# A change to a kernel

A Trainium2 kernel in Tile. Each change is traced through the code before it is run; then its result is given, and at the end why.

## The inputs

From the reference program:

~~~python
D_MODEL = 1024
BATCH = 1
SEQ = 512
DEPTH = 2
GRID_W = 64
CTX_LEN = 256
N_MIXERS = 4
D_FF = -(-8 * D_MODEL // (3 * 256)) * 256
DEEPNORM_ALPHA = (2 * DEPTH) ** 0.25
DEEPNORM_BETA = (8 * DEPTH) ** -0.25
LN_EPS = 1e-5
RMS_EPS = 1e-6
ROPE_BASE = 10000.0
CHUNK = 64
NEG_INF = -1e30
RET_HEADS = 4
RET_DK = D_MODEL // RET_HEADS
RET_DV = 2 * RET_DK
NA_HEADS = 16
NA_DH = D_MODEL // NA_HEADS
NA_WIN_ROWS = 8
NA_WIN_COLS = 16
NA_QBLOCK_W = 16
NA_BAND_W = NA_QBLOCK_W + NA_WIN_COLS
MLA_HEADS = 16
MLA_NOPE = 64
MLA_ROPE = 32
MLA_V = 64
MLA_Q_LORA = 512
MLA_KV_LORA = 256
MLA_QBLOCK = 128
HG_EXPAND = 128
HG_HEADS = D_MODEL // HG_EXPAND
HG_DI = D_MODEL // HG_HEADS
HG_FDIM = HG_HEADS * HG_EXPAND
DEPTH_2 = 1
HEAD_DIM = 64
SCALE = HEAD_DIM ** -0.5
NEG_INF_2 = -1e30
EPS = 1e-6
A_GROUPS = ((128, 1), (512, 4), (2048, 16))
A_HEADS_PER_GROUP = 4
A_HEADS = A_HEADS_PER_GROUP * len(A_GROUPS)
A_WIDTH = A_HEADS * HEAD_DIM
A_OUT = A_HEADS_PER_GROUP * HEAD_DIM
def setup_inputs(seed=0):
    out = dict(first_inputs(seed))
    for name, value in second_inputs(seed + 1).items():
        if name != "x":
            out[name + "_2"] = value
    return out
def setup_inputs(seed=0):
    import zlib
    import numpy as np
    out = dict(_drawn_inputs(seed))
    spreads = {}
    factors = {'ada_b': 4.115, 'na_rpb': 64.0, 'lru_ba_2': 46.386, 'lru_bx_2': 23.389}
    for name, (base, spread) in spreads.items():
        noise = np.random.default_rng([zlib.crc32(name.encode()), seed]).standard_normal(out[name].shape)
        drawn = base * np.exp(spread * noise) if base else spread * noise
        out[name] = jnp.asarray(drawn.astype(out[name].dtype))
    for name, factor in factors.items():
        out[name] = (out[name] * factor).astype(out[name].dtype)
    return out
~~~

## The kernel

This version passes the check below. Parts that the changes do not touch are left out, as marked.

~~~python
import math
from contextlib import ExitStack
import numpy as np
import concourse.bacc as bacc
import concourse.bass as bass
import concourse.tile as tile
from concourse import mybir
from concourse.bass_utils import run_bass_kernel_spmd
F32, F32R, I32 = mybir.dt.float32, mybir.dt.float32r, mybir.dt.int32
AF, ALU = mybir.ActivationFunctionType, mybir.AluOpType
AX = mybir.AxisListType.X
PSUM = bass.MemoryType.PSUM
ALPHA = float(np.float32(4 ** 0.25))
NEG = -1e30
NSLOT = 76
WB = 3
RB = 3
NF = 22
GROUP_BACK = (128, 512, 2048)
GROUP_DIL = (1, 4, 16)
class Nul:
    def __getattr__(self, n):
        return self
    def __call__(self, *a, **k):
        return self
    def __getitem__(self, k):
        return self
NUL = Nul()
class Acts:
    def __init__(self):
        self.lat, self.ctx = {}, {}
    def ap(self, k, hl, part, c0, c1):
        if part == "l":
            return self.lat[k, hl][:, c0:c1]
        o = (k % 2) * 256
        return self.ctx[k // 2, hl][:, o + c0:o + c1]
class Stream:
    def __init__(self, nc, pool, io, order):
        self.nc, self.pool, self.io, self.order = nc, pool, io, order
        self.rec = []
        self.d = self.e = self.f = self.p = 0
        self.raw, self.hl = {}, {}
    def src(self, i):
        name, j = self.order[i]
        return self.io["w_" + name][j]
    def load(self):
        t = self.pool.tile([128, 1024], F32, name="raw", tag="raw", bufs=RB)
        self.nc.sync.dma_start(t, self.src(self.d))
        self.raw[self.d] = t
        self.d += 1
    def pump(self):
        if self.order is None:
            return
        n = len(self.order)
        while self.d < n and self.d - self.e < RB:
            self.load()
        while self.e < n and self.e - self.f < WB:
            raw = self.raw.pop(self.e)
            h = self.pool.tile([128, 1024], F32R, name="wh", tag="wh", bufs=WB)
            l = self.pool.tile([128, 1024], F32R, name="wl", tag="wl", bufs=WB)
            self.nc.scalar.activation(h, raw, AF.Copy)
            self.nc.vector.tensor_tensor(l, raw, h, op=ALU.subtract)
            self.hl[self.e] = (h, l)
            self.e += 1
            if self.d < n:
                self.load()
    def get(self, name, j):
        if self.order is None:
            self.rec.append((name, j))
            return NUL, NUL
        assert self.order[self.p] == (name, j)
        if self.p not in self.hl:
            self.pump()
        self.p += 1
        return self.hl.pop(self.p - 1)
    def done(self, n=1):
        self.f += n
        self.pump()
def interleave(a, na, b, nb):
    ia = ib = 0
    da = db = False
    while not (da and db):
        if db or (not da and ia * nb <= ib * na):
            try:
                next(a)
                ia += 1
            except StopIteration:
                da = True
        else:
            try:
                next(b)
                ib += 1
            except StopIteration:
                db = True
def drain(g):
    for _ in g:
        pass
def body(nc, tc, io, sp, wp, pp, dp, order, stop=None, dbg=None):
    ws = Stream(nc, wp, io, order)
    PE, ACT, DVE, POOL = nc.tensor, nc.scalar, nc.vector, nc.gpsimd
    def S(dt=F32, name="s"):
        return sp.tile([128, 512], dt, name=name, tag="s", bufs=NSLOT)
    def big(name):
        return sp.tile([128, 1584], F32, name=name, tag="big", bufs=2)
    def bank():
        return pp.tile([128, 512], F32, name="bank", tag="bank", bufs=8)
    def small(shape, name, bufs=4, dt=F32):
        return sp.tile(shape, dt, name=name, tag="sm_" + name, bufs=bufs)
    def dump(name, ap):
        if dbg is not None and order is not None and name in dbg:
            nc.sync.dma_start(dbg[name], ap)
    hooks = []
    clock = [0]
    def after(n, fn):
        hooks.append((clock[0] + n, fn))
    def tick(n=1):
        clock[0] += n
        while True:
            due = [h for h in hooks if h[0] <= clock[0]]
            if not due:
                return
            hooks.remove(due[0])
            due[0][1]()
    def flush():
        while hooks:
            hooks.pop(0)[1]()
    background = []
    def bg(n=1):
        for _ in range(n):
            while background:
                try:
                    next(background[0])
                    break
                except StopIteration:
                    background.pop(0)
    ada_done = set()
    def bg_until(*keys):
        while not all(k in ada_done for k in keys):
            bg()
    def split_psum(src, hi, lo, scale=None):
        if scale is None:
            ACT.activation(hi, src, AF.Copy)
            DVE.tensor_tensor(lo, src, hi, op=ALU.subtract)
        else:
            ACT.activation(hi, src, AF.Copy, scale=scale)
            DVE.scalar_tensor_tensor(lo, src, scale, hi, op0=ALU.mult, op1=ALU.subtract)
    def split_sb(src, hi, lo, eng=None):
        ACT.activation(hi, src, AF.Copy)
        (eng or DVE).tensor_tensor(lo, src, hi, op=ALU.subtract)
    def rsqrt(out, v):
        g = small([128, 1], "rs_g", dt=I32)
        h = small([128, 1], "rs_h")
        t = small([128, 1], "rs_t")
        DVE.tensor_scalar(g, v.bitcast(I32), -0.5, float(0x5F3759DF), op0=ALU.mult, op1=ALU.add)
        DVE.tensor_scalar(h, v, -0.5, None, op0=ALU.mult)
        y = g.bitcast(F32)
        for it in range(3):
            DVE.tensor_tensor(t, y, y, op=ALU.mult)
            DVE.tensor_tensor(t, t, h, op=ALU.mult)
            DVE.scalar_tensor_tensor(out if it == 2 else y, t, 1.5, y, op0=ALU.add, op1=ALU.mult)
    def mm3(out, a, b, start, stop):
        PE.matmul(out, a[0], b[0], start=start, stop=False)
        PE.matmul(out, a[0], b[1], start=False, stop=False)
        PE.matmul(out, a[1], b[0], start=False, stop=stop)
    kp = sp
    ident = kp.tile([128, 128], F32, name="ident", tag="ident", bufs=1)
    nc.gpsimd.dma_start(ident, io["ident"])
    NCOL = io["cols"].shape[1] if order is not None else 1
    cols = kp.tile([128, NCOL], F32, name="cols", tag="cols", bufs=1)
    nc.gpsimd.dma_start(cols, io["cols"])
    cofs = COLS
    def col(name, j=0, n=1):
        return cols[:, cofs[name] + j:cofs[name] + j + n]
    ones = kp.tile([128, 128], F32, name="ones", tag="ones", bufs=1)
    DVE.memset(ones, 1.0)
    cond = kp.tile([128, 16], F32, name="cond", tag="cond", bufs=1)
    ACT.activation(cond, col("c", 0, 16), AF.Silu)
    mcol = [[[kp.tile([128, 8], F32, name=f"mc{l}{c}{p}", tag=f"mc{l}{c}{p}", bufs=1) for p in range(2)]
             for c in range(6)] for l in range(2)]
    gate_bc = {}
    def ada_start(chunk):
        rows = [S(name="rows") for _ in range(2)]
        for g in range(2):
            ps = bank()
            for kk in range(4):
                raw = wp.tile([128, 1024], F32, name="raw", tag="raw", bufs=RB)
                nc.sync.dma_start(raw, io["w_ada"][(chunk * 2 + g) * 4 + kk])
                for j in range(2):
                    k = 2 * kk + j
                    PE.matmul(ps[0:2, :], cond[:, 2 * k:2 * k + 2], raw[:, j * 512:j * 512 + 512],
                              start=(k == 0), stop=(k == 7))
            ACT.activation(rows[g][0:2, :], ps[0:2, :], AF.Copy)
        pc = bank()
        for k in range(8):
            PE.matmul(pc[:, 2 * k:2 * k + 2], rows[k // 4][0:2, (k % 4) * 128:(k % 4) * 128 + 128],
                      ident[0:2, 0:2], start=True, stop=True)
        for p in range(2):
            DVE.tensor_tensor(mcol[0][chunk][p], pc[:, p:16:2], col("ada_b", chunk * 8, 8), op=ALU.add)
    def ada_bg(l, chunk, parts):
        acc = {(p, g): None for p in range(parts) for g in range(2)}
        for g in range(2):
            for kk in range(4):
                for j in range(2):
                    k = 2 * kk + j
                    w = S(name="aw")
                    nc.sync.dma_start(w, io["w_ada"][((l * 6 + chunk) * 2 + g) * 4 + kk][:, j * 512:j * 512 + 512])
                    yield
                    for p in range(parts):
# ... lines 209 to 214 left out
        if chunk in (2, 5):
            for p in range(parts):
                gate_bc[l, chunk, p] = []
                for g in range(2):
                    ps = bank()
                    PE.matmul(ps, ones, acc[p, g], start=True, stop=True)
                    t = S(name="gbc")
                    src = io["ada_b"][l:l + 1, chunk * 1024 + g * 512:chunk * 1024 + g * 512 + 512]
                    nc.sync.dma_start(t, src.to_broadcast([128, 512]))
                    DVE.tensor_tensor(t, ps, t, op=ALU.add)
                    gate_bc[l, chunk, p].append(t)
                    yield
        else:
            for p in range(parts):
                pc = bank()
                for k in range(8):
                    PE.matmul(pc[:, k:k + 1], acc[p, k // 4][:, (k % 4) * 128:(k % 4) * 128 + 128],
                              ones[:, 0:1], start=True, stop=True)
                DVE.tensor_tensor(mcol[l][chunk][p], pc[:, 0:8], col("ada_b", l * 48 + chunk * 8, 8), op=ALU.add)
                yield
        ada_done.add((l, chunk))
    def out_banks(parts):
        return {p: bank() for p in parts}
    def t_mm(banks, w, act, ks, kts, cut=None, wk0=0):
        h, l = w
        for k in ks:
            wa = (h[:, (k - wk0) * 128:(k - wk0) * 128 + 128], l[:, (k - wk0) * 128:(k - wk0) * 128 + 128])
            for pi, (wi, xi) in enumerate(((0, 0), (0, 1), (1, 0))):
                for p, b in banks.items():
                    c0, c1 = (0, 256 if p == "c" else 512) if cut is None else cut
                    PE.matmul(b[:, c0:c1], wa[wi], act.ap(k, xi, p, c0, c1),
                              start=(k == kts[0] and pi == 0), stop=(k == kts[-1] and pi == 2))
    def t_gemm(name, j, act, parts, kt=8):
        w = ws.get(name, j)
        banks = out_banks(parts)
        t_mm(banks, w, act, range(kt), range(kt))
        return banks
    def t_gemm_first(keys, act, segs):
        wts = [ws.get(*k) for k in keys]
        parts = []
        for s in segs:
            if s[0] not in parts:
                parts.append(s[0])
        banks = [out_banks(parts) for _ in keys]
        for part, c0, c1, pre in segs:
            if pre is not None:
                pre()
            for b, w in zip(banks, wts):
# ... lines 263 to 265 left out
    def r_mm(out, act, k, part, t0, w, o, n, start, stop):
        mm3(out, [act.ap(k, i, part, t0, t0 + 128) for i in range(2)], [w[i][:, o:o + n] for i in range(2)],
            start, stop)
    def r_sweep(name, base, nslab, act, tiles, k0=0, tail=0, on_tile=None, banks=None, fill=None, first=0,
                pre=None, width=512):
        banks = [bank() for _ in tiles] if banks is None else banks
        kps = 1024 // width
        def part_mm(i, s, w):
            part, t0 = tiles[i]
            for kk in range(kps):
                k = kps * s + kk
                r_mm(banks[i][:, 0:width], act, k0 + k, part, t0, w, kk * width, width, k == 0, k == kps * nslab - 1)
        if first:
            wts = [ws.get(name, base + s) for s in range(first)]
            for i in range(len(tiles)):
# ... lines 281 to 304 left out
    def add_gated(R, i, half, b, gate):
        if gate is None:
            DVE.tensor_tensor(R[i][half], b, R[i][half], op=ALU.add)
        else:
            t = S(name="gt")
            DVE.tensor_tensor(t, b, gate[half], op=ALU.mult)
            POOL.tensor_tensor(R[i][half], t, R[i][half], op=ALU.add)
    stats = {}
    def ln_half(R, i, half):
        if half == 0:
            stats[i] = small([128, 2, 6], "bn", bufs=8)
        DVE.bn_stats(stats[i][:, half, :], R[i][half])
    def ln_rstd(i):
        mv = small([128, 2], "mv", bufs=8)
        DVE.bn_aggr(mv, stats[i])
        v = small([128, 1], "lnv", bufs=8)
        DVE.tensor_scalar(v, mv[:, 1:2], 1e-5, None, op0=ALU.add)
        rstd = small([128, 1], "rstd", bufs=8)
        rsqrt(rstd, v)
        return mv, rstd
    def ln_norm(R, i):
        mv, rstd = ln_rstd(i)
        for half in range(2):
            DVE.tensor_scalar(R[i][half], R[i][half], mv[:, 0:1], rstd, op0=ALU.subtract, op1=ALU.mult)
    def rms_rows(R, i, n=1024):
        ss = small([128, 2], "ss", bufs=8)
        for half in range(2):
            j = S(name="sq")
            ACT.activation(j, R[i][half], AF.Square, accum_out=ss[:, half:half + 1])
        v = small([128, 1], "rv", bufs=8)
        DVE.tensor_tensor(v, ss[:, 0:1], ss[:, 1:2], op=ALU.add)
        DVE.tensor_scalar(v, v, 1.0 / n, 1e-6, op0=ALU.mult, op1=ALU.add)
        rstd = small([128, 1], "rstd", bufs=8)
        rsqrt(rstd, v)
        return rstd
    def to_T(rows, part, c0, act, G, Bc):
        for kb in range(4):
# ... lines 342 to 360 left out
            else:
                for kk in range(2):
# ... lines 363 to 369 left out
                    POOL.tensor_tensor(lo, src, hi, op=ALU.subtract)
    def bcast_row(src, scale):
        out = []
        for half in range(2):
            t = S(name="bc")
            nc.sync.dma_start(t, src[:, half * 512:half * 512 + 512].to_broadcast([128, 512]))
            if scale is not None:
                ACT.activation(t, t, AF.Copy, scale=scale)
            out.append(t)
        return out
    def affine_rows(R, i, ga, ba):
        for half in range(2):
            POOL.tensor_tensor(R[i][half], R[i][half], ga[half], op=ALU.mult)
            POOL.tensor_tensor(R[i][half], R[i][half], ba[half], op=ALU.add)
    def coef(l, ci_sc, ci_sh, p, g=None, b=None):
        G = small([128, 8], "cG", bufs=6)
        Bc = small([128, 8], "cB", bufs=6)
        DVE.tensor_scalar(G, mcol[l][ci_sc][p], 1.0, None, op0=ALU.add)
        if g is None:
            return G, mcol[l][ci_sh][p]
        DVE.tensor_tensor(Bc, G, b, op=ALU.mult)
        DVE.tensor_tensor(Bc, Bc, mcol[l][ci_sh][p], op=ALU.add)
        DVE.tensor_tensor(G, G, g, op=ALU.mult)
        return G, Bc
# ... lines 394 to 400 left out
    U = big("U")
# ... lines 402 to 405 left out
    lg = kp.tile([128, 32], F32, name="lg", tag="lg", bufs=1)
# ... lines 407 to 431 left out
    ygd = [dp.tile([6, 128, 512], F32, name=f"ygd{h}", tag=f"ygd{h}") for h in range(3)]
    def rope(b1, b2, dst):
        t = [S(name="rp") for _ in range(4)]
        DVE.tensor_tensor(t[0], b1, cosT, op=ALU.mult)
        DVE.tensor_tensor(t[1], b2, sinT, op=ALU.mult)
        DVE.tensor_tensor(t[2], b1, sinT, op=ALU.mult)
        DVE.tensor_tensor(t[3], b2, cosT, op=ALU.mult)
        POOL.tensor_tensor(t[0], t[0], t[1], op=ALU.subtract)
        POOL.tensor_tensor(t[2], t[2], t[3], op=ALU.add)
        for j in range(2):
            for hl in range(2):
                dst.lat[j, hl] = S(F32R, "qk")
            split_sb(t[2 * j], dst.lat[j, 0], dst.lat[j, 1], POOL)
# ... lines 445 to 462 left out
    def ret_v(h):
        banks = r_sweep("ret_v", h * 4, 4, aT, TL0, fill=bg)
        V = []
        for i in range(6):
            hi, lo = S(F32R, "v"), S(F32R, "v")
            split_psum(banks[i], hi, lo)
            V.append((hi, lo))
        ws.done()
        return V
    def ret_g(h):
        banks = r_sweep("ret_g", h * 4, 4, aT, TL0, fill=bg)
        out = []
        for i in range(6):
            t = S(name="g")
            ACT.activation(t, banks[i], AF.Silu)
            out.append(t)
        ws.done()
        return out
    def ret_strip(h):
# ... lines 482 to 499 left out
        ACT.activation(st, st, AF.Copy, scale=0.0625)
        return st
    def perm(ap):
        return ap.rearrange("p (r n c) -> p n r c", r=8, n=4)
    def ret_s(q, k, st):
        A = Acts()
# ... lines 506 to 531 left out
    def ret_av(A, V, g, h, sink):
        for i, (part, t0) in enumerate(TL0):
# ... lines 534 to 549 left out
            bg()
    def yg_sink(h, done):
        stage = {}
        def sink(i, part, t0, yg):
# ... lines 554 to 571 left out
    def yg_spill(h):
        def done(stage):
            for f in range(4):
                nc.gpsimd.dma_start(ygd[h][f], stage["l"][f])
            for j in range(2):
                nc.gpsimd.dma_start(ygd[h][4 + j], stage["c"][j])
        return done
    def yg_final(h, stage):
        for f in range(4):
            ygT.lat[4 * h + f, 0], ygT.lat[4 * h + f, 1] = S(F32R, "yT"), S(F32R, "yT")
            split_sb(stage["l"][f], ygT.lat[4 * h + f, 0], ygT.lat[4 * h + f, 1], POOL if f % 2 else DVE)
        for j in range(2):
            ygT.ctx[2 * h + j, 0], ygT.ctx[2 * h + j, 1] = S(F32R, "yT"), S(F32R, "yT")
            split_sb(stage["c"][j], ygT.ctx[2 * h + j, 0], ygT.ctx[2 * h + j, 1])
    def yg_reload(h):
        stage = {"l": [S(name="ygl") for _ in range(4)], "c": [S(name="ygc") for _ in range(2)]}
        for f in range(4):
            nc.sync.dma_start(stage["l"][f], ygd[h][f])
        for j in range(2):
            nc.sync.dma_start(stage["c"][j], ygd[h][4 + j])
        yg_final(h, stage)
    for h in range(4):
        q, k = ret_qk(h)
        st = ret_strip(h)
        V = ret_v(h)
        A = ret_s(q, k, st)
# ... lines 598 to 604 left out
    R = []
    for i in range(6):
        R.append([S(name="R") for _ in range(2)])
        for half in range(2):
            nc.sync.dma_start(R[i][half], io["xr"][i][:, half * 512:half * 512 + 512])
            ACT.activation(R[i][half], R[i][half], AF.Copy, scale=ALPHA)
    def bound(sweep0, sweep1, R, tiles, gates, chain, segs_T, early=True):
        n = len(tiles)
        banks = sweep0()
# ... lines 614 to 618 left out
        def on_tile(i):
            add_gated(R, i, 1, banks1[i], gates[i])
            if early:
                ln_half(R, i, 1)
            chain(i)
            if i >= 2 and i % 2 == 0:
                segs_T(i // 2 - 1)
        banks1 = [None] * n
        sweep1(on_tile, banks1)
    def lazy_banks(store, n):
        for i in range(n):
            store[i] = bank()
        return store
    bg_until((0, 2), (0, 3), (0, 4))
    gates = [gate_bc[0, 2, 1]] * 2 + [gate_bc[0, 2, 0]] * 4
    GF = [coef(0, 4, 3, p, col("ln_g", 0, 8), col("ln_b", 0, 8)) for p in range(2)]
    uT = Acts()
    def segs0(act, GB):
        def T(pair):
            if pair == 0:
                to_T([R[0], R[1]], "c", 0, act, *GB[1])
            else:
                to_T([R[2 * pair], R[2 * pair + 1]], "l", 256 * (pair - 1), act, *GB[0])
        return T
# ... lines 643 to 649 left out
    def ffn1_evac(bg_, bu, fT, j, j0):
# ... lines 651 to 662 left out
        if "c" in bg_:
            DVE.tensor_tensor(tc_[:, 0:256], bu["c"][:, 0:256], tc_[:, 0:256], op=ALU.mult)
            split_sb(tc_[:, 0:256], fT.ap(jj, 0, "c", 0, 256), fT.ap(jj, 1, "c", 0, 256), POOL)
    def ffn1(name, act, parts, j0, j1, first=None):
        fT = Acts()
        for j in range(j0, j1):
# ... lines 669 to 682 left out
    def affine_later(R, idx, ga, ba, then=None):
        for n, i in enumerate(idx):
            def f(i=i):
                affine_rows(R, i, ga, ba)
                if then is not None:
                    then(i)
            after(2 * n + 3, f)
# ... lines 690 to 697 left out
    first = [("c", 0, 256, None), ("l", 0, 256, lambda: T0(2)), ("l", 256, 512, None)]
    for ci, (j0, j1) in enumerate(chunks):
# ... lines 700 to 707 left out
        else:
            bg_until((1, 0), (1, 1))
            GF = [coef(1, 1, 0, p, col("ln_g", 8, 8), col("ln_b", 8, 8)) for p in range(2)]
# ... lines 711 to 718 left out
    h0d = dp.tile([512, 1024], F32, name="h0d", tag="h0d")
    def h0_store(i):
        n = i - 2
        for half in range(2):
            for r in range(8):
                nc.gpsimd.dma_start(h0d[r * 64 + n * 16:r * 64 + n * 16 + 16, half * 512:half * 512 + 512],
                                    R[i][half][r * 16:r * 16 + 16])
    affine_later(R, range(2, 6), ga, ba, h0_store)
    vd = dp.tile([6, 128, 1024], F32, name="vd", tag="vd")
    msk = big("msk")
    nc.sync.dma_start(msk[:, 0:896], io["na_mask"])
    def na_v(half):
        pre = {2: lambda: T1(2)} if half == 0 else {}
        banks = r_sweep("na_v", half * 4, 4, aT, TL0, first=2 if half == 0 else 0, pre=pre, fill=bg)
        for i in range(6):
            t = S(name="vs")
            ACT.activation(t, banks[i], AF.Copy)
            nc.gpsimd.dma_start(vd[i][:, half * 512:half * 512 + 512], t)
        ws.done()
    HT = {}
    def q_stack(ps, scale, qa, qb, ql):
        for q, p0 in ((qa, 0), (qb, 64)):
            for o in (0, 64):
                ACT.activation(q[o:o + 64], ps[p0:p0 + 64], AF.Copy, scale=scale)
            DVE.scalar_tensor_tensor(ql[p0:p0 + 64], ps[p0:p0 + 64], scale, q[p0:p0 + 64], op0=ALU.mult,
                                     op1=ALU.subtract)
    def k_stack(ps, p0, kt):
        ACT.activation(kt[p0:p0 + 64], ps[p0:p0 + 64], AF.Copy)
        DVE.tensor_tensor(kt[64 - p0:128 - p0], ps[p0:p0 + 64], kt[p0:p0 + 64], op=ALU.subtract)
    def na_proj(p):
# ... lines 749 to 753 left out
        A, B = {"o": 0}, {"o": 64}
# ... lines 755 to 759 left out
        raw, rawc = S(name="vr"), S(name="vr")
# ... lines 761 to 790 left out
    def qk_mm(out, H, q0, kt, c0, c1):
        o = H["o"]
        PE.matmul(out, H["q"][:, q0:q0 + 128], kt[:, c0:c1], start=True, stop=False)
        PE.matmul(out, H["ql"][o:o + 64, q0:q0 + 128], kt[o:o + 64, c0:c1], start=False, stop=True)
    KB = ((0, 2), (0, 3), (1, 4), (2, 4))
    def na_bias(h):
        raw = S(name="br")
        nc.sync.dma_start(raw[:, 0:384], io["rpb"][h])
        bm = [S(name="bm"), S(name="bm")]
        v = [bm[0][:, 0:256], bm[1][:, 0:384], bm[1][:, 0:384], bm[0][:, 256:512]]
        POOL.tensor_tensor(v[0], raw[:, 128:384], msk[:, 0:256], op=ALU.add)
        POOL.tensor_tensor(v[1], raw[:, 0:384], msk[:, 256:640], op=ALU.add)
        POOL.tensor_tensor(v[3], raw[:, 0:256], msk[:, 640:896], op=ALU.add)
        return v
    def na_scores(h):
        H = HT[h]
# ... lines 807 to 836 left out
    def na_trans(h):
        H = HT[h]
        H["pt"] = []
        for j in range(6):
# ... lines 841 to 849 left out
            N = 128 * len(ns)
# ... lines 851 to 857 left out
    OT = {}
    def pv(b, H, n0=None):
        for j, (hi, lo, c0, N) in enumerate(H["pt"]):
            v = H["vc"][:, j] if j < 2 else H["v"][:, j - 2]
            PE.matmul(b[:, c0:c0 + N], v, hi, start=(j == 0), stop=False)
            PE.matmul(b[:, c0:c0 + N], v, lo, start=False, stop=(j == 5))
    def na_out(h):
        H = HT.pop(h)
# ... lines 866 to 872 left out
        p0 = (h % 2) * 64
# ... lines 874 to 877 left out
    od = dp.tile([8, 128, 512], F32, name="od", tag="od")
    def na_attn(p):
        for h in (2 * p, 2 * p + 1):
            if h < 16:
                na_scores(h)
                yield
            if h > 0:
                na_trans(h - 1)
                yield
                na_out(h - 1)
                yield
            if h == 16:
                return
# ... lines 891 to 901 left out
    def load_oT(p):
        for hl in range(2):
            oT.lat[p, hl] = S(F32R, "oT2")
        if p in OT:
            t = OT.pop(p)
        else:
            t = S(name="or")
            nc.sync.dma_start(t, od[p])
        split_sb(t, oT.lat[p, 0], oT.lat[p, 1])
# ... lines 911 to 915 left out
    R = []
    for i in range(4):
        R.append([S(name="R") for _ in range(2)])
# ... lines 919 to 921 left out
    GF = coef(1, 4, 3, 0, col("ln_g", 16, 8), col("ln_b", 16, 8))
    uT = Acts()
    def seg1(act, G, B, rows):
        def T(pair):
            to_T([rows[2 * pair], rows[2 * pair + 1]], "l", 256 * pair, act, G, B)
        return T
# ... lines 928 to 936 left out
    first = [("l", 0, 256, None), ("l", 256, 512, lambda: T2(1))]
# ... lines 938 to 940 left out
    X = {}
    def chain_h(i):
        mv, rstd = ln_rstd(i)
        for half in range(2):
            DVE.scalar_tensor_tensor(R[i][half], R[i][half], mv[:, 0:1], ga[half], op0=ALU.subtract, op1=ALU.mult)
            DVE.scalar_tensor_tensor(R[i][half], R[i][half], rstd, ba[half], op0=ALU.mult, op1=ALU.add)
        chain_x(i)
    def chain_x(i):
        rs = rms_rows(R, i)
        X[i] = [S(name="X") for _ in range(2)]
        for half in range(2):
            DVE.tensor_scalar(X[i][half], R[i][half], rs, None, op0=ALU.mult)
# ... lines 953 to 958 left out
    h1d = dp.tile([4, 2, 128, 512], F32, name="h1d", tag="h1d")
# ... lines 960 to 962 left out
    frd = dp.tile([20, 640], F32, name="frd", tag="frd")
    frx = dp.tile([20, 128, 640], F32, name="frx", tag="frx")
    def bias_rows():
        tab, hot = S(name="tab"), [S(name="hot") for _ in range(2)]
        nc.gpsimd.dma_start(tab[0:36, 0:20], io["rel_tab"])
        for g in range(2):
            nc.gpsimd.dma_start(hot[g][0:36, 0:320], io["rel_hot"][:, g * 320:g * 320 + 320])
        for g in range(2):
            b = bank()
            PE.matmul(b[0:20, 0:320], tab[0:36, 0:20], hot[g][0:36, 0:320], start=True, stop=True)
            t = S(name="fr")
            ACT.activation(t[0:20, 0:320], b[0:20, 0:320], AF.Copy)
            nc.gpsimd.dma_start(frd[:, g * 320:g * 320 + 320], t[0:20, 0:320])
        nc.gpsimd.dma_start(frx, frd[:, None, :].to_broadcast([20, 128, 640]))
    def strips(heads):
        t = big("strips")
        if order is not None:
            for i, h in enumerate(heads):
                f = frx[h]
                nc.gpsimd.dma_start(t[:, i * 512:i * 512 + 512],
                                    bass.AP(tensor=f.tensor, offset=f.offset + 127, ap=[[639, 128], [1, 512]]))
        return [t[:, i * 512:i * 512 + 512] for i in range(len(heads))]
    VT = {}
    def v_proj(name, base, nslab, heads, width=512, first=0, pre=None):
        banks = r_sweep(name, base, nslab, hT, TL1, first=first, pre=pre, width=width, fill=bg)
        for i in range(4):
            for g in range(width // 256):
                t = S(F32R, "vt")
                t4 = t.rearrange("p (h x c) -> p h x c", h=4, x=2)
                src = banks[i][:, g * 256:g * 256 + 256].rearrange("p (h c) -> p h c", h=4)
                ACT.activation(t4[:, :, 0, :], src, AF.Copy)
                DVE.tensor_tensor(t4[:, :, 1, :], src, t4[:, :, 0, :], op=ALU.subtract)
                for hh in range(4):
                    VT[heads[g * 4 + hh], i] = t[:, hh * 128:hh * 128 + 128]
        ws.done()
    def b2_proj(qn, kn, t, heads):
# ... lines 999 to 1003 left out
        A, B = {"o": 0}, {"o": 64}
# ... lines 1005 to 1020 left out
    class Soft:
        def __init__(self, heads, st):
            self.heads, self.st = heads, st
            n = len(heads)
            self.n = n
            self.mx, self.nm = small([128, 12], "mx2"), small([128, 4], "nm2")
            self.den = small([128, 12], "den2")
            self.rd = small([128, 4], "rd2")
            self.s = {}
            self.pt = {}
# ... lines 1031 to 1059 left out
        def trans(self, g):
            out = []
            for j in range(4):
# ... lines 1063 to 1065 left out
                N = 128 * (4 - j)
# ... lines 1067 to 1075 left out
        def pv(self, g):
            if g == 0:
                self.o = bank()
            for j, (hi, lo) in enumerate(self.pt.pop(g)):
                v = VT[self.heads[g], j]
                PE.matmul(self.o[:, j * 128:512], v, hi, start=(g == 0 and j == 0), stop=False)
                PE.matmul(self.o[:, j * 128:512], v, lo, start=False, stop=(g == self.n - 1 and j == 3))
        def out(self, dst):
            t = S(name="ot")
            ACT.activation(t[0:64], self.o[64:128], AF.Copy)
            DVE.tensor_tensor(dst, self.o[0:64], t[0:64], op=ALU.add)
    def out_pair(store, j, sf, act):
        if j % 2 == 0:
            store[j // 2] = S(name="oP")
        t = store[j // 2]
        sf.out(t[(j % 2) * 64:(j % 2) * 64 + 64])
        if j % 2 == 1:
            act.lat[j // 2, 0], act.lat[j // 2, 1] = S(F32R, "oT2"), S(F32R, "oT2")
            split_sb(t, act.lat[j // 2, 0], act.lat[j // 2, 1])
# ... lines 1095 to 1114 left out
    CST = {}
# ... lines 1116 to 1134 left out
    def chain(*gs):
        for g in gs:
            yield from g
    def gen(fn, *a, **k):
        fn(*a, **k)
        yield
    def heads_a(t):
        return [2 * t, 2 * t + 1]
    def proj_a(t):
        return b2_proj("b2_qa", "b2_ka", t, heads_a(t))
    def proj_c(t):
        return b2_proj("b2_qc", "b2_kc", t, [12 + 2 * t, 13 + 2 * t])
# ... lines 1147 to 1154 left out
    def vc_gen():
        v_proj("b2_vc", 0, 4, list(range(12, 20)))
        yield
# ... lines 1158 to 1174 left out
    LC = {}
    def lru_prep():
# ... lines 1177 to 1180 left out
        c = kp.tile([128, 48], F32, name="lruc", tag="lruc", bufs=1)
        lam = col("lam", 0, 4)
        m, e, s1, s2, pl = (c[:, 4 * i:4 * i + 4] for i in range(5))
        DVE.tensor_scalar(m, lam, -1.0, 0.0, op0=ALU.mult, op1=ALU.max)
        DVE.tensor_scalar(e, lam, -1.0, None, op0=ALU.mult)
        DVE.tensor_tensor(e, e, lam, op=ALU.min)
        ACT.activation(e, e, AF.Exp)
        DVE.tensor_scalar(s1, e, 2.0, None, op0=ALU.add)
        DVE.reciprocal(s1, s1)
# ... lines 1190 to 1201 left out
    def lru():
# ... lines 1203 to 1205 left out
        for f in range(4):
# ... lines 1207 to 1213 left out
            yield
            ba, bx = bank(), bank()
            PE.matmul(ba, LC["wa"][:, f * 128:f * 128 + 128], t, start=True, stop=True)
            PE.matmul(bx, LC["wx"][:, f * 128:f * 128 + 128], t, start=True, stop=True)
            w[f], ti[f] = S(name="lw"), S(name="li")
            ACT.activation(w[f], ba, AF.Tanh, bias=LC["ba"][:, f:f + 1], scale=0.5)
            ACT.activation(ti[f], bx, AF.Tanh, bias=LC["bx"][:, f:f + 1], scale=0.5)
            ACT.activation(w[f], w[f], AF.Tanh, bias=LC["sp2"][:, f:f + 1], scale=LC["sp2"][:, f:f + 1])
            yield
            DVE.scalar_tensor_tensor(ti[f], ti[f], 1.0, t, op0=ALU.add, op1=ALU.mult)
# ... lines 1224 to 1245 left out
        ada_done.add("lru")
    background.append(lru())
    mT = Acts()
    R = []
    for grp in range(2):
        ms = range(4 * grp, 4 * grp + 4)
        th = {}
        for m in ms:
            for x in range(3):
                b = t_gemm("b2_gt", x * 8 + m, hT, ("l",))
                th[m, x] = S(name="th")
                ACT.activation(th[m, x], b["l"], AF.Tanh, scale=0.5)
                ws.done()
                tick()
                bg(2)
        if grp == 0:
            bg_until("lru")
            for i in range(4):
                R.append([S(name="R") for _ in range(2)])
                for half in range(2):
                    nc.sync.dma_start(R[i][half], h1d[i, half])
        w = ws.get("pa", grp)
        for m in ms:
            b = bank()
            o = (m % 4) * 256
            t_mm({"l": b}, (w[0][:, o:o + 256], w[1][:, o:o + 256]), oa, range(2), range(2))
            DVE.scalar_tensor_tensor(th[m, 0], th[m, 0], 1.0, b, op0=ALU.add, op1=ALU.mult)
        ws.done()
        for m in ms:
            w = ws.get("pbc", m)
            bb, bc = bank(), bank()
            t_mm({"l": bb}, w, ob, range(4), range(4))
            DVE.scalar_tensor_tensor(th[m, 1], th[m, 1], 1.0, bb, op0=ALU.add, op1=ALU.mult)
# ... lines 1279 to 1282 left out
            mT.lat[m, 0], mT.lat[m, 1] = S(F32R, "mT"), S(F32R, "mT")
            ACT.activation(mT.lat[m, 0], th[m, 0], AF.Copy, scale=0.5)
            DVE.scalar_tensor_tensor(mT.lat[m, 1], th[m, 0], 0.5, mT.lat[m, 0], op0=ALU.mult, op1=ALU.subtract)
            ws.done()
            tick()
        dump("mg" + str(grp), th[4 * grp, 0])
# ... lines 1289 to 1292 left out
    none4 = [None] * 4
    bound(lambda: r_sweep("b2_out", 0, 4, mT, TL1),
          lambda f, st: r_sweep("b2_out", 4, 4, mT, TL1, tail=2, on_tile=f, banks=lazy_banks(st, 4)),
          R, TL1, none4, chain_x, T4, early=False)
    del mT
    first = [("l", 0, 256, None), ("l", 256, 512, lambda: T4(1))]
    dump("x2", R[0][0])
    fT = ffn1("b2_gu", uT, ("l",), 0, NF, first)
    gfin = bcast_row(io["g_final"], None)
    def finish(i):
        rs = rms_rows(R, i)
        for half in range(2):
            t = S(name="fin")
            DVE.scalar_tensor_tensor(t, R[i][half], rs, gfin[half], op0=ALU.mult, op1=ALU.mult)
            nc.sync.dma_start(io["out"][i * 128:i * 128 + 128, half * 512:half * 512 + 512], t)
    bound(lambda: r_sweep("b2_dn", 0, 11, fT, TL1),
          lambda f, st: r_sweep("b2_dn", 11, 11, fT, TL1, tail=2, on_tile=f, banks=lazy_banks(st, 4)),
          R, TL1, none4, finish, lambda p: None, early=False)
    return ws.rec
COLS = {}
def _layout(inp):
# ... lines 1314 to 1317 left out
    io = {"xT": allx.T.reshape(8, 128, 768), "xr": allx.reshape(6, 128, 1024)}
    def pack_t(w):
        K, M = w.shape
        return w.reshape(K // 128, 128, M // 128, 128).transpose(2, 1, 0, 3).reshape(M // 128, 128, K)
    def pack_r(w):
        K, N = w.shape
        return w.reshape(K // 256, 2, 128, N // 512, 512).transpose(3, 0, 2, 1, 4).reshape(-1, 128, 1024)
# ... lines 1325 to 1334 left out
    def add(name, a):
        nonlocal pos
        COLS[name] = pos
        pos += a.shape[1]
        cols.append(a)
    def cv(v):
        return v.reshape(-1, 128).T
    w = inp["na_w_qkv"]
    io["w_na_q"], io["w_na_k"], io["w_na_v"] = pack_t(w[:, :1024]), pack_t(w[:, 1024:2048]), pack_r(w[:, 2048:])
    io["w_na_out"] = pack_r(inp["na_w_out"])
    rp = np.zeros((16, 15, 64), f)
    rp[:, :, 16:47] = inp["na_rpb"]
    r, ci = np.arange(8), np.arange(16)
# ... lines 1348 to 1363 left out
    for n, a in (("lru_wa", inp["lru_wa_2"][0]), ("lru_wx", inp["lru_wx_2"][0])):
        d = np.zeros((4, 2, 64, 2, 64), f)
        for i in range(2):
            d[:, i, :, i, :] = a.reshape(4, 2, 64, 64)[:, i]
        io[n] = d.reshape(4, 128, 128).transpose(1, 0, 2).reshape(128, 512)
    sel = np.zeros((4, 20), f)
    for h in range(20):
        sel[h // 4 if h < 12 else 3, h] = 1
# ... lines 1372 to 1390 left out
    io.update(_consts())
    return {k: np.ascontiguousarray(v) for k, v in io.items()}
def _consts():
    f = np.float32
    out = {"ident": np.eye(128, dtype=f)}
    p = np.arange(128)
    u_lat = np.arange(560)[None] - 48 - ((p // 16) * 64 + p % 16)[:, None]
    u_ctx = np.arange(384)[None] - 128 - p[:, None]
    w_ctx = np.arange(640)[None] - 128 - p[:, None]
    out["utab"] = np.concatenate([u_lat, u_ctx, w_ctx], 1).astype(f)
    t = np.arange(512)
    inv = (f(10000.0) ** (-np.arange(64, dtype=f) / f(64))).astype(f)
    ang = np.concatenate([(t // 64).astype(f)[:, None] * inv, (t % 64).astype(f)[:, None] * inv], -1).astype(f)
    tp = t.reshape(8, 4, 16).transpose(1, 0, 2).ravel()
    out["rope"] = np.stack([np.cos(ang)[tp].T, np.sin(ang)[tp].T]).astype(f)
    c = np.arange(64)
    ws_ = np.clip(c - 8, 0, 48)
    ok = (c[None] >= ws_[:, None]) & (c[None] < ws_[:, None] + 16)
    m = np.where(ok, f(0), f(NEG)).astype(f)
    parts = []
    for n, k0, k1 in ((0, 0, 2), (1, 0, 3), (3, 2, 4)):
        t = m[n * 16:n * 16 + 16, k0 * 16:k1 * 16].reshape(1, 16, k1 - k0, 1, 16)
        parts.append(np.broadcast_to(t, (8, 16, k1 - k0, 8, 16)).reshape(128, -1))
    d = 511 - np.arange(640)
    dd = np.maximum(d, 0)
    big = 16 + (np.log(np.maximum(dd, 1).astype(f) / f(16)) / f(math.log(2048 / 16)) * f(16)).astype(np.int32)
    bk = np.where(dd < 16, dd, np.minimum(big, 31))
    hot = np.zeros((36, 640), f)
    hot[bk, np.arange(640)] = d >= 0
    for g in range(4):
        bad = d < 0
        if g < 3:
            bad = bad | (d > GROUP_BACK[g]) | (d % GROUP_DIL[g] != 0)
        hot[32 + g] = np.where(bad, f(NEG), f(0))
    out["rel_hot"] = hot
    out["na_mask"] = np.concatenate(parts, 1)
    return out
def build(nc, arrays, dbg=None, outs=(), **kw):
    io = {n: nc.dram_tensor(n, a.shape, mybir.dt.from_np(a.dtype), kind="ExternalInput").ap()
          for n, a in arrays.items()}
    for n, shape in outs:
        io[n] = nc.dram_tensor(n, shape, F32, kind="ExternalOutput").ap()
    order = body(NUL, NUL, NUL, NUL, NUL, NUL, NUL, None, **kw)
    with tile.TileContext(nc) as tc, ExitStack() as es:
        sp = es.enter_context(tc.tile_pool(name="sb", bufs=1))
        wp = es.enter_context(tc.tile_pool(name="wt", bufs=1))
        pp = es.enter_context(tc.tile_pool(name="ps", bufs=1, space=PSUM))
        dp = es.enter_context(tc.tile_pool(name="dr", bufs=1, space=bass.MemoryType.DRAM))
        es.enter_context(tc.manual_schedule())
        body(nc, tc, io, sp, wp, pp, dp, order, dbg={n: io[n] for n, _ in outs}, **kw)
def kernel(**inputs):
    arrays = _layout({n: np.asarray(a) for n, a in inputs.items()})
    nc = bacc.Bacc("TRN2", target_bir_lowering=False, num_devices=1)
    build(nc, arrays, outs=[("out", (512, 1024))])
    r = run_bass_kernel_spmd(nc, [arrays], core_ids=[0])
    return r.results[0]["out"].reshape(1, 512, 1024)
~~~

## The check

Each version is built for the chip and then run in the instruction-level simulator with its race detector on. The run must end, and the outputs must be finite and agree with the reference within bounds. A version can fail by a data race, a semaphore race, a deadlock, NaN or inf, wrong values, a read of memory that it has not written, or a refusal by the build. The simulator fills memory that was never written with NaN and refuses most reads of bytes that still belong to an earlier tile. Tile gives a tile its slot at its first write; tiles of one tag take their slots in the order in which the code first writes them, while other ready work may be reordered; a deadlock over slots is found when the kernel is built.

## Change 1, to the kernel above

~~~diff
--- before.py
+++ after.py
@@ -18,6 +18,245 @@
 NF = 22
 GROUP_BACK = (128, 512, 2048)
 GROUP_DIL = (1, 4, 16)
+class Eng:
+    def __init__(self, rec, name, obj):
+        self.rec, self.name, self.obj = rec, name, obj
+    def __getattr__(self, meth):
+        fn = getattr(self.obj, meth)
+        def call(*a, **k):
+            self.rec.add(self.name, meth, fn, a, k)
+        return call
+class Pools:
+    def __init__(self, rec, pool):
+        self.rec, self.pool = rec, pool
+    def tile(self, shape, dtype, name, tag, bufs=1):
+        t = self.pool.tile(shape, dtype, name=name, tag=tag, bufs=bufs)
+        self.rec.tiles[t.tensor.name] = (tag, bufs)
+        return t
+class Recorder:
+    WINDOW = 2500
+    SETS = {"Silu": ("silu",), "Exp": ("exp",), "Tanh": ("exp", "silu", "gelu"), "Sqrt": ("sqrt",),
+            "Gelu_apprx_tanh": ("gelu",)}
+    def __init__(self, nc):
+        self.nc = nc
+        self.ops, self.tiles, self.hist = [], {}, {}
+        self.bias = 0
+        self.fin = {}
+        for n in ("tensor", "vector", "scalar", "gpsimd", "sync"):
+            setattr(self, n, Eng(self, n, getattr(nc, n)))
+    @staticmethod
+    def region(ap):
+        dims = ap.ap
+        ext = sum((c - 1) * abs(s) for s, c in dims[1:]) + 1
+        if ap.space == bass.MemoryType.DRAM:
+            s, c = dims[0]
+            return (0, 1, ap.offset, ap.offset + (c - 1) * abs(s) + ext)
+        pitch, n = dims[0]
+        p0, f0 = divmod(ap.offset, pitch)
+        if ap.space == PSUM:
+            return (0, 128, 0, 512)
+        return (p0, p0 + n, f0, f0 + ext)
+    def add(self, eng, meth, fn, a, k):
+        i = len(self.ops)
+        outs = [a[0]] + [v for n, v in k.items() if n == "accum_out"]
+        ins = [v for v in a[1:] if isinstance(v, bass.AP)]
+        ins += [v for n, v in k.items() if n != "accum_out" and isinstance(v, bass.AP)]
+        preds, names = set(), []
+        for w, aps in ((False, ins), (True, outs)):
+            for ap in aps:
+                n = ap.tensor.name
+                if n not in self.tiles:
+                    continue
+                r = self.region(ap)
+                names.append(n)
+                h = self.hist.setdefault(n, [])
+                keep = []
+                for e in h:
+                    j, we, q = e
+                    hit = (w or we) and q[0] < r[1] and r[0] < q[1] and q[2] < r[3] and r[2] < q[3]
+                    if hit and j != i:
+                        preds.add(j)
+                    if not (w and hit and r[0] <= q[0] and q[1] <= r[1] and r[2] <= q[2] and q[3] <= r[3]):
+                        keep.append(e)
+                keep.append((i, w, r))
+                self.hist[n] = keep
+        self.ops.append((eng, meth, fn, a, k, preds, list(dict.fromkeys(names)), i + self.bias))
+    def cost(self, op):
+        eng, meth, _, a, k = op[:5]
+        out = a[0]
+        n = 1
+        for _, c in out.ap[1:]:
+            n *= c
+        ps = any(isinstance(v, bass.AP) and v.space == PSUM for v in a)
+        if meth == "dma_start":
+            b = 4 * n * out.ap[0][1]
+            return (60.0 if eng == "sync" else 1040.0), b / 360.0
+        if eng == "tensor":
+            m = a[2] if meth == "matmul" else a[1]
+            f = 4 if meth == "matmul" and m.dtype == F32 else 1
+            return max(n, 256) * f / 2.4 + 1, 0
+        if eng == "scalar":
+            src = a[1]
+            n = 1
+            for _, c in src.ap[1:]:
+                n *= c
+            ptr = sum(isinstance(k.get(x), bass.AP) for x in ("bias", "scale"))
+            return n / 1.2 + (145 if ps else 94) + 93 * ptr, 0
+        if eng == "gpsimd":
+            return n * 2.3 + 70, 0
+        if meth in ("reduce_max", "tensor_reduce", "bn_stats"):
+            n = 1
+            for _, c in a[1].ap[1:]:
+                n *= c
+        fast = meth in ("tensor_scalar", "tensor_copy", "memset") and not ps
+        return n / (1.92 if fast else 0.96) + 69, 0
+    def issue(self):
+        import heapq
+        ops = self.ops
+        N = len(ops)
+        nsucc = [[] for _ in range(N)]
+        npred = [0] * N
+        for i, op in enumerate(ops):
+            npred[i] = len(op[5])
+            for j in op[5]:
+                nsucc[j].append(i)
+        first, last, left = {}, {}, {}
+        allocs = [[] for _ in range(N)]
+        for i, op in enumerate(ops):
+            for n in op[6]:
+                if n not in first:
+                    first[n] = i
+                    allocs[i].append(n)
+                last[n] = i
+                left[n] = left.get(n, 0) + 1
+        cap = {}
+        level = {}
+        for n, (tag, bufs) in self.tiles.items():
+            if n in first:
+                cap[tag] = bufs
+                level.setdefault(tag, np.zeros(N + 1, np.int32))
+        for n in first:
+            t = self.tiles[n][0]
+            level[t][first[n]] += 1
+            level[t][last[n] + 1] -= 1
+        for t in level:
+            level[t] = np.cumsum(level[t])
+        used = {t: 0 for t in cap}
+        waiting = {t: [] for t in cap}
+        done = [False] * N
+        ready_t = [0.0] * N
+        engs = ("tensor", "vector", "scalar", "gpsimd", "sync")
+        ready = {e: [] for e in engs}
+        free = {e: 0.0 for e in engs}
+        dma_free = 0.0
+        front = 0
+        beyond = []
+        events = []
+        seq = 0
+        aset = None
+        start = [0.0] * N
+        def push(t, kind, x):
+            nonlocal seq
+            heapq.heappush(events, (t, seq, kind, x))
+            seq += 1
+        def arrive(i):
+            if i >= front + self.WINDOW:
+                heapq.heappush(beyond, i)
+            else:
+                heapq.heappush(ready[ops[i][0]], (ops[i][7], i))
+        for i in range(N):
+            if npred[i] == 0:
+                push(0.0, "r", i)
+        now = 0.0
+        nd = 0
+        while nd < N:
+            progressed = True
+            while events and events[0][0] <= now:
+                t, _, kind, x = heapq.heappop(events)
+                if kind == "r":
+                    arrive(x)
+                elif kind == "f":
+                    tag = self.tiles[x][0]
+                    used[tag] -= 1
+                    for i in waiting[tag]:
+                        arrive(i)
+                    waiting[tag] = []
+            while progressed:
+                progressed = False
+                for e in engs:
+                    if free[e] > now or not ready[e]:
+                        continue
+                    held = None
+                    while ready[e]:
+                        pr, i = heapq.heappop(ready[e])
+                        ok = True
+                        for n in allocs[i]:
+                            t = self.tiles[n][0]
+                            need = sum(self.tiles[m][0] == t for m in allocs[i])
+                            if used[t] + need > cap[t] or (
+                                    i > front and level[t][front:i].max() + need > cap[t]):
+                                ok = False
+                                waiting[t].append(i)
+                                break
+                        if ok:
+                            held = i
+                            break
+                    if held is None:
+                        continue
+                    i = held
+                    op = ops[i]
+                    for n in allocs[i]:
+                        t = self.tiles[n][0]
+                        used[t] += 1
+                        level[t][front:i] += 1
+                    hold, xfer = self.cost(op)
+                    if e == "scalar" and op[1] == "activation":
+                        s = self.SETS.get(op[3][2].name)
+                        if s is not None and aset not in s:
+                            aset = s[0]
+                            hold += 1283
+                    start[i] = now
+                    end = now + hold
+                    free[e] = end
+                    if op[1] == "dma_start":
+                        b = max(now + (1100 if e == "sync" else 1700), dma_free)
+                        dma_free = b + xfer
+                        fin = dma_free + (900 if e == "sync" else 1500)
+                    else:
+                        fin = end
+                    push(end, "w", e)
+                    done[i] = True
+                    nd += 1
+                    for j in nsucc[i]:
+                        npred[j] -= 1
+                        ready_t[j] = max(ready_t[j], fin + (60 if ops[j][0] != e else 0))
+                        if npred[j] == 0:
+                            push(max(ready_t[j], now), "r", j)
+                    for n in op[6]:
+                        left[n] -= 1
+                        self.fin[n] = max(self.fin.get(n, 0.0), fin)
+                        if left[n] == 0:
+                            push(self.fin[n] + 60, "f", n)
+                    moved = False
+                    while front < N and done[front]:
+                        front += 1
+                        moved = True
+                    if moved:
+                        while beyond and beyond[0] < front + self.WINDOW:
+                            j = heapq.heappop(beyond)
+                            heapq.heappush(ready[ops[j][0]], (ops[j][7], j))
+                        for t in waiting:
+                            if waiting[t]:
+                                for j in waiting[t]:
+                                    heapq.heappush(ready[ops[j][0]], (ops[j][7], j))
+                                waiting[t] = []
+                    progressed = True
+            if nd < N:
+                now = events[0][0]
+        self.estimate = max(free.values())
+        for i in sorted(range(N), key=lambda i: (start[i], i)):
+            _, _, fn, a, k = ops[i][:5]
+            fn(*a, **k)
 class Nul:
     def __getattr__(self, n):
         return self
@@ -1437,7 +1676,10 @@
         pp = es.enter_context(tc.tile_pool(name="ps", bufs=1, space=PSUM))
         dp = es.enter_context(tc.tile_pool(name="dr", bufs=1, space=bass.MemoryType.DRAM))
         es.enter_context(tc.manual_schedule())
-        body(nc, tc, io, sp, wp, pp, dp, order, dbg={n: io[n] for n, _ in outs}, **kw)
+        rec = Recorder(nc)
+        body(rec, tc, io, *(Pools(rec, p) for p in (sp, wp, pp, dp)), order, dbg={n: io[n] for n, _ in outs}, **kw)
+        rec.issue()
+        return rec
 def kernel(**inputs):
     arrays = _layout({n: np.asarray(a) for n, a in inputs.items()})
     nc = bacc.Bacc("TRN2", target_bir_lowering=False, num_devices=1)
~~~

### Trace

1. The diff, hunk by hunk.
 - New class `Eng`: wraps an engine. Each call goes to `rec.add` and returns None.
 - New class `Pools`: forwards `tile`, storing `(tag, bufs)` under `t.tensor.name`.
 - New class `Recorder`: `region`, `add`, `cost`, `issue`. It touches the order of every instruction, and so the slots of all tags with more than one slot (`s` 76, `bank` 8, `raw`, `wh`, `wl` 3, `big` 2, small tags 4 to 8). No shape, constant or operand changes.
 - `build`: `body` receives `rec` in place of `nc` and wrapped pools; then `rec.issue()` makes the real calls.

2. Does `body` survive the wrapper? The printed calls use `nc.tensor`, `nc.vector`, `nc.scalar`, `nc.gpsimd` and `nc.sync`, and `Recorder.__init__` sets exactly these five. No printed line uses a return value of an engine call. Every printed output is positional, so `a[0]` is the output; `accum_out=ss[:, half:half + 1]` is the only keyword output and is added to `outs`. Keyword inputs such as `bias=LC["ba"][...]` are caught by the `isinstance(v, bass.AP)` filter. Every printed `tile` call passes `name` and `tag`; DRAM tiles leave out `bufs` and get 1, as the pool had. The first pass with `NUL` stays outside the recorder.

3. Are whole tiles seen as inputs? `ACT.activation(h, raw, AF.Copy)` passes a tile without a slice. The kernel uses tiles as access patterns throughout: `v.bitcast(I32)`, `t.rearrange(...)`, `f.tensor`, `f.offset`. The recorder also reads `ap.ap` as a list on them. The printed uses are consistent with one type. The definition of that type is not printed, so this keeps a small residue.

4. Are dependences complete? For `Stream.pump`:
 - op a, DMA, writes `raw`.
 - op b, ACT, reads `raw` and writes `h`: the write entry of a hits, so preds = {a}.
 - op c, DVE, reads `raw` and `h`, writes `l`: preds = {a, b}; b's read of `raw` is no hit, both being reads.
 - A later matmul reads `h`, `l`: preds {b}, {c}.
 In an in-place step, `DVE.tensor_tensor(t, t, h, ...)`, the read entry of i is added first; the write then hits it, but `j != i` keeps it out of preds. Older entries wholly inside the new write are dropped, after being put into preds, so ordering remains transitive. No read-after-write, write-after-read or write-after-write inside a tile is lost.

5. Are regions wide enough? For SBUF, `divmod(ap.offset, pitch)` gives the start partition and column. `q[64:128]` of a 512-wide tile has offset 64*512, hence p0 = 64. The extent is a bounding box over later dims, so strided views like `t4[:, :, 1, :]` may be ordered too much but never too little. A bitcast F32 to I32 keeps the element size. A DRAM region is a linear range: the skewed read of `frx[h]` covers offset 127 to 127 + 127*639 + 512 = 81792, inside the 81920 elements of that head, and hits the single write of `frx`. Row writes into `h0d` from partition groups have bounding ranges too, so readers follow all of them.

6. PSUM order. `region` returns `(0, 128, 0, 512)` for every PSUM operand, so any two writes into one bank tile are in program order. In `ada_start`, eight `start=True` groups share `pc`. In `Soft.pv`, the first matmul alone has `start=True` and later heads add to the same bank. By the Trainium skill's page on PSUM, `first_mm` clears the bits of the whole bank in the quadrants written; a swap would destroy sums. The full-bank region prevents a swap. Interleaved groups lie in different tiles, hence different banks.

7. Two readers, ACT and DVE, of one bank (`split_psum`): the DVE op also reads `hi`, which ACT writes, so they are chained. For pairs without such a link, the recorder adds no edge. Can they collide? The real calls still pass through the framework, which serializes any same-bank pair of two engines within a tensor. Closed there, whichever order is chosen.

8. Is the issue order topological? A successor gets `max(ready_t[j], now)` with `ready_t` at least `fin` of each predecessor, and `fin` is at least `now + hold` with hold above 0 (smallest matmul: 256/2.4 + 1). So start of successor > start of predecessor, and `sorted(..., key=(start, i))` keeps each edge. Per-engine queues are cuts of one topological order, so data waits cannot form a cycle.

9. Slots in the real build. A slot is counted back only at event "f", at `self.fin[n] + 60`, when `left[n] == 0`, meaning all accessors have started. A tile that takes it starts no earlier, so in the sorted order all accessors of the old tile come first. At no place in the order do more than `bufs` tiles of a tag live. Since the slot goes at first write and not at `tile()`, creating all tiles during recording takes no slots. Does a Python reference held in `self.ops` delay the release? Release depends on a tile's accessors, not on references.

10. Can the list scheduler itself get stuck and reach `events[0][0]` on an empty heap? `level[t][x]` counts tiles live at x in program order. The former code was issued under `manual_schedule` in that order and built, so level is likely at most cap.
 - Early op i > front: needs `level[front:i].max() + need <= cap`, then adds 1 over that range. Example `bank`, cap 8: level 8 anywhere between blocks it; 7 admits it.
 - A tile in use at front is counted in `level[front]`, either from its own span or from the added range, so used + need for the front op is at most 8 once frees have drained.
 - The front op has only done predecessors and lies in the window; if it was parked in `waiting`, both "f" and a moving `front` put it back.
 First trip: front = 0, the identity DMA allocates `ident`, used 0 + 1 <= 1. Middle: `wh` with 3 in use parks the next ACT split until the matmuls end. Last: `front` reaches N, `nd == N`, the loop ends. Ops past front + 2500 sit in `beyond` and return as front moves. No stall found.

11. Tags across pools share one dictionary. `raw`, `wh`, `wl`, `s`, `big`, `bank`, `ygd0`, `vd`, `frx` do not clash, and both `raw` sites pass RB = 3. Are tensor names unique when calls of `S` repeat a name? If not, accounting would merge tiles. Distinct tensors in one program need distinct names, but no printed line shows the suffixing.

12. `cost` on real calls: `op[3][2].name` is the function of `activation(out, in, func)`; `a[2].dtype` is the moving operand; `bn_stats` has `a[1]`. A wrong estimate moves only order. Untracked `io` tensors are read-only inputs, and each block of `io["out"]` is written once.

13. Unseen parts: `a_attn`, `b2_proj`, `bound`, `lru`, `r_sweep`, `scores`, `to_T` and others may contain an engine call with a keyword output or another `nc` member. No finding rests on that.

14. Weighing. No fault emerged. The riskiest new thing is an out-of-order first write under full `s` or `bank`; it is closed by the check on `level[t][front:i].max() + need > cap[t]` together with frees only after the last accessor. Next comes reordering within a PSUM bank, closed by the full-bank region. The forecast is a pass, with a residue for tile naming and left-out calls.

Verdict before the run: it passes the check (chance of passing: 80 in 100).

### Result

The version deadlocked.

~~~text
DeadlockException: Deadlock detected!
Tile kt_1974 (needed by I-13894, InstActivation from kernel.py::259) is waiting for a slot of tag 's' of pool 'sb' (bufs=76); all of that tag's slots are held by acc_1942, act_1809, act_1810, act_1813, act_1814, act_1817, act_1818, act_1821, act_1822, act_1839, act_1840, act_1841, act_1842, act_1845, act_1846, act_1847, act_1848, act_1851, act_1852, act_1853, act_1854, act_1857, act_1858, act_1859, act_1860, aw_2712, aw_2714, aw_2715, aw_2716, aw_2717, aw_2718, aw_2719, bm_1981, bm_1982, bm_1999, bm_2000, bm_2054, bm_2055, bm_2090, bm_2145, bm_2181, bm_2236, bm_2272, bm_2327, bm_2363, bm_2418, [cut]
Tile raw_2039 (needed by I-14125, InstDMACopy from kernel.py::259) is waiting for a slot of tag 'raw' (without tag= or offset=, a tile's tag is its name) of pool 'wt' (bufs=3); all of that tag's slots are held by raw_1959, raw_1966, raw_1979.
If the tiles on a line above must be live at the same time, raise bufs= for their tag or give some of them another tag.
  line 1686, in kernel: build(nc, arrays, outs=[("out", (512, 1024))])
  line 1673, in build: with tile.TileContext(nc) as tc, ExitStack() as es:
~~~

## Trying a fix

The message says that `kt_1974`, wanted by I-13894, finds all 76 slots of `s` held; the holder list is cut. `raw_2039` waits behind three held `raw` slots, likely a consequence. `issue` charges a tile only at `first[n]`, its first accessor in program order. `add` links accessors only where regions overlap. In `q_stack`, the ACT writes of `q[0:64]` and `q[64:128]` are unlinked, so the second may start first. The real build gives the slot then, while `used` still counts nothing, so other tiles are admitted beyond 76. The missing link in `add` sets this off. A repair can make the charged operation the first one issued. One edge from it to every later accessor does so for all tags, split writes in left-out lines included.

~~~diff
--- before.py
+++ after.py
@@ -43,4 +43,5 @@
         self.bias = 0
         self.fin = {}
+        self.born = {}
         for n in ("tensor", "vector", "scalar", "gpsimd", "sync"):
             setattr(self, n, Eng(self, n, getattr(nc, n)))
@@ -70,4 +71,7 @@
                 r = self.region(ap)
                 names.append(n)
+                born = self.born.setdefault(n, i)
+                if born != i:
+                    preds.add(born)
                 h = self.hist.setdefault(n, [])
                 keep = []
~~~

Every accessor now starts after the operation that `allocs` charges, so a real slot is taken exactly where `used` rises, and it is returned after the last accessor. The live count in the issued order then stays within 76 and within 3. The added edges all point forward in program order, so they form no cycle. The remaining risk is a second difference between the recorder and the build, or a dependence hidden in left-out lines. Chance of passing: 80 in 100.

The patched version passed the check.

The run passed, which confirms that edges from each tile's charged operation are enough for the check; the patched version was not run on a chip. The patch cures the accounting and keeps the change whole. It gives up a little freedom: in `na_bias` the write of `v[3]` can no longer precede that of `v[0]`. Charging whichever accessor `issue` starts first, in place of `first[n]`, would keep that freedom; no run tested it.

## Why change 1 failed

Slot accounting holds only if a tile is charged no later than the first write really issued on it. The rule follows from the stated one, that a tile gets its slot at its first write, and from `allocs`, which does not list the tile for any other accessor, so that such an operation is never tested against `cap` for that tile. Before the change the calls were made in program order, so the first accessor in the code was also the real first write.

On a chip. The build stops while the instructions are being ordered, so no program exists and nothing reaches a chip.

The trace in hindsight. Step 9 is wrong: "At no place in the order do more than `bufs` tiles of a tag live". It checked only the release side and took the op charged in `allocs` to be the real first write. Step 10 then argued that `used` stays within `cap`, which says nothing of slots already taken that `used` had not yet counted; its "No stall found" concerns only the recorder's own loop. Step 14 rested on both, and its claim that an out-of-order first write under full `s` is closed by the `level` check is false: an op with empty `allocs` never meets that check.

Step 4 was right about data edges but tested only tiles written whole. The disjoint halves of `bm[0]` in `na_bias` have no edge between them under the `hit` test in `add`. Following one parked allocator in `while ready[e]` to the next pop would have shown that its sibling, with empty `allocs`, can be issued ahead.

To carry over. When a change reorders instructions with its own slot accounting, check that each tile is charged no later than the first write really issued on it. Test this on tiles written in disjoint pieces, where region overlap gives no edge.
